# A change to a kernel

A Trainium2 kernel in raw Bass. Each change is traced through the code before it is run; then its result is given, and at the end why.

## The inputs

From the reference program:

~~~python
D_MODEL = 1024
BATCH = 1
SEQ = 2048
DEPTH = 1
D_MIX = D_MODEL
HG_HEADS = 4
HG_DK = 128
HG_DV = 128
HG_WIDTH = HG_HEADS * HG_DV
HG_CHUNK = 64
AT_HEADS = 8
AT_HEAD_DIM = 64
AT_WIDTH = AT_HEADS * AT_HEAD_DIM
DILATED_PATTERNS = ((128, 1), (512, 4), (2048, 16))
ATT_BLOCK = 128
ROPE_THETA = 10000.0
NORM_EPS = 1e-6
IN_SPLITS = (HG_HEADS * HG_DK, HG_HEADS * HG_DK, HG_WIDTH, HG_WIDTH,
             AT_WIDTH, AT_WIDTH, AT_WIDTH, AT_WIDTH)
IN_COLS = sum(IN_SPLITS)
kernel_name = "hgrn2_dilated_attn_parallel_hybrid"
_drawn_inputs = setup_inputs
def setup_inputs(seed: int = 0) -> dict:
    key = jax.random.key(seed)
    ks = jax.random.split(key, 8)
    x = jax.random.normal(ks[0], (BATCH, SEQ, D_MODEL), jnp.float32)
    norm_w = 1.0 + 0.02 * jax.random.normal(ks[1], (DEPTH, D_MODEL), jnp.float32)
    w_in = jax.random.normal(ks[2], (DEPTH, D_MODEL, IN_COLS), jnp.float32) * D_MODEL ** -0.5
    hgrn_lb_logits = 0.5 * jax.random.normal(ks[3], (DEPTH + 1, HG_HEADS * HG_DK), jnp.float32)
    hg_norm_w = 1.0 + 0.02 * jax.random.normal(ks[4], (DEPTH, HG_HEADS * HG_DV), jnp.float32)
    w_out = jax.random.normal(ks[5], (DEPTH, D_MIX, D_MODEL), jnp.float32) * D_MIX ** -0.5
    final_norm_w = 1.0 + 0.02 * jax.random.normal(ks[6], (D_MODEL,), jnp.float32)
    return {"x": x, "norm_w": norm_w, "w_in": w_in, "hgrn_lb_logits": hgrn_lb_logits,
            "hg_norm_w": hg_norm_w, "w_out": w_out, "final_norm_w": final_norm_w}
def setup_inputs(seed=0):
    import zlib
    import numpy as np
    out = dict(_drawn_inputs(seed))
    spreads = {}
    factors = {'norm_w': 4.613, 'hgrn_lb_logits': 2.71, 'hg_norm_w': 7.514, 'final_norm_w': 2.738}
    for name, (base, spread) in spreads.items():
        noise = np.random.default_rng([zlib.crc32(name.encode()), seed]).standard_normal(out[name].shape)
        drawn = base * np.exp(spread * noise) if base else spread * noise
        out[name] = __import__('jax').numpy.asarray(drawn.astype(out[name].dtype))
    for name, factor in factors.items():
        out[name] = (out[name] * factor).astype(out[name].dtype)
    return out
~~~

## The kernel

This version passes the check below. Parts that the changes do not touch are left out, as marked.

~~~python
import itertools
from contextlib import ExitStack
import numpy as np
import concourse.bass as bass
from concourse import mybir
F32 = mybir.dt.float32
F32R = mybir.dt.float32r
I32 = mybir.dt.int32
ALU = mybir.AluOpType
ACT = mybir.ActivationFunctionType
P = 128
SEQ, D = 2048, 1024
# ... lines 13 to 16 left out
AT_BLOCKS = AT_UNITS * 4
AT_TILES = AT_UNITS * 16
# ... lines 19 to 23 left out
NEAR_SLOTS = 3
FAR_SLOTS = 6
# ... lines 26 to 33 left out
BT = SEQ // BLOCKS
CH = BT // P
# ... lines 36 to 52 left out
        tiles = [("T", u, tile + i) for i in range(HG_TILES[u][b])]
# ... lines 54 to 77 left out
def steps_before(kind, step):
    return sum(k == kind for k, _, _ in HG_STEPS[:HG_STEPS.index(step)])
# ... lines 80 to 95 left out
def far_runs(tile):
    runs, kk, many = [], 0, tile // CH % BLOCKS + 1
    while kk < many:
        run = min(many - kk, FAR_SLOTS - far_slot(tile, kk) % FAR_SLOTS)
        runs.append((kk, run))
        kk += run
# ... lines 102 to 104 left out
def build(nc, x, w_groups, w_units, w_out, norm_w, gate_g, lb_logits, final_w, rope, near_mask, far_mask, tri_masks, out):
# ... lines 106 to 109 left out
    wt_dram = nc.dram_tensor("mix_weights", (AT_BLOCKS, 2, 2, BT), F32, kind="Internal").ap()
    stat_dram = nc.dram_tensor("far_stats", (AT_BLOCKS, BT * 4), F32, kind="Internal").ap()
    with ExitStack() as ctx:
# ... lines 113 to 115 left out
        def sem(name):
            return ctx.enter_context(nc.semaphore(name))
        bank = [ctx.enter_context(nc.psum_tensor(f"bank{i}", [P, 512], F32)) for i in range(8)]
        U_HI, U_LO, W_AT, STAGE, IDENT, SG, VG, ROOM_AT, NW = 0, 16384, 32768, 40960, 41984, 42112, 42368, 42880, 57040
# ... lines 120 to 126 left out
        ident = at("ident", IDENT, [P])
# ... lines 128 to 134 left out
            def take(self, *shape):
                n = int(np.prod(shape))
                a = room[:, self.at:self.at + n]
                self.at += n
                assert self.at <= ROOM, self.at
                if len(shape) == 2:
                    a = a.rearrange("p (a b) -> p a b", a=shape[0])
                elif len(shape) == 3:
                    a = a.rearrange("p (a b c) -> p a b c", a=shape[0], b=shape[1])
                return a
# ... lines 145 to 152 left out
        qb, kb, fb, Ab, Rb, Vb = (r.take(BT) for _ in range(6))
        sgq, osq = r.take(BT), r.take(BT)
        base_k, base_q, lev8, lev16, lev32, lev64 = (r.take(BT) for _ in range(6))
# ... lines 156 to 158 left out
        states = [r.take(CH, P) for _ in range(2)]
        tot = {h: r.take(BT // h) for h in (8, 16, 32, 64, 128)}
        vg_blk = [r.take(CH, GC) for _ in range(2)]
# ... lines 162 to 164 left out
        xt = [p.take(D) for _ in range(2)]
        p2 = Room()
        p2.at = (3 * P + 2 * HG_UNITS + 2 + 3 * HG_UNITS + 16 + (HG_UNITS + 1) * P + P)
        xn = [p2.take(D) for _ in range(2)]
        xsq = p2.take(D)
        un = [p2.take(KT_N, P) for _ in range(2)]
        xt += [p2.take(D) for _ in range(2)]
# ... lines 172 to 179 left out
        def take(name, shape, dt=F32):
            where = spot[0]
            spot[0] += int(np.prod(shape))
            assert spot[0] <= NW, spot[0]
            return at(name, where, shape, dt), where
# ... lines 185 to 187 left out
        r1, _ = take("r1", [BT])
        t2, t2_at = take("t2", [BT])
        t3, _ = take("t3", [BT])
        turned = [at("turned0", t1_at, [2, BT], F32R), at("turned1", t2_at, [2, BT], F32R)]
        tab, tab_at = take("tab", [2, BT])
        wide = at("wide", tab_at, [2, BT])
        far_v, _ = take("far_v", [FAR_SLOTS, P])
        near_v, _ = take("near_v", [NEAR_SLOTS, P])
        p_far, _ = take("p_far", [2, BT])
        far_m, _ = take("far_m", [BT])
        gate, _ = take("gate", [BT])
        st_near = [take(f"st_near{s}", [CH, 4])[0] for s in range(2)]
        st_far = [take(f"st_far{s}", [CH, 4])[0] for s in range(2)]
        st_farn = [take(f"st_farn{s}", [CH, 4])[0] for s in range(2)]
        top, ea, eb, den, tsum = (take(s, [CH, 2])[0] for s in ("top", "ea", "eb", "den", "tsum"))
        w16, _ = take("w16", [2, 2, CH])
        u_raw = at("u_raw", U_LO, [KT_N, SEQ])
        wo_hi = [u_hi[:, :, 512 * s:512 * s + 512] for s in range(2)]
        wo_lo = [u_lo[:, :, 512 * s:512 * s + 512] for s in range(2)]
        wo_raw = [u_raw[:, :, 512 * s:512 * s + 512] for s in range(2)]
        strips = iter([U + SEQ * k + D + 512 * z for U in (U_HI, U_LO) for k in range(KT_N) for z in range(2)])
        def late(name, shape, dt=F32):
            where = [next(strips) for _ in range(int(np.prod(shape)) // 512)]
            assert where[-1] - where[0] < D
            return at(name, where[0], shape, dt)
        mT_hi = [late(f"mT_hi{s}", [KT_N, P], F32R) for s in range(2)]
        strip_of_lo = U_HI + SEQ * 2 + D
        mT_lo = [late(f"mT_lo{s}", [KT_N, P], F32R) for s in range(2)]
        xr = [late(f"xr{s}", [D]) for s in range(MX_SLOTS)]
# ... lines 217 to 232 left out
        for i, name in enumerate(("S3", "S4")):
            rows = slice(4 * i, 4 * i + 4)
            parts[name] = (mT_hi[0][:, rows, :], mT_lo[0][:, rows, :], mT_raw[:, rows, :])
# ... lines 236 to 248 left out
        def weights_step(n):
            return 2 if n == AT_BLOCKS - 1 else 1
# ... lines 251 to 271 left out
        lb_cur = sem("lb_cur")
        rs_half, dve_step, pool_step = sem("rs_half"), sem("dve_step"), sem("pool_step")
        a_ready, b_ready, z_ready = sem("a_ready"), sem("b_ready"), sem("z_ready")
        a_read, b_read, th_done = sem("a_read"), sem("b_read"), sem("th_done")
        z_done, roped, qk_hi = sem("z_done"), sem("roped"), sem("qk_hi")
        qk_lo, tab_landed = sem("qk_lo"), sem("tab_landed")
        ks_landed = [sem(f"ks_landed{h}") for h in range(2)]
        qd_landed = [sem(f"qd_landed{h}") for h in range(2)]
        mask_landed, s_ready, s_taken = sem("mask_landed"), sem("s_ready"), sem("s_taken")
        e_done, pt_mm, pt_near_far1 = sem("e_done"), sem("pt_mm"), sem("pt_near_far1")
        pt_far0, pv_mm, o_read = sem("pt_far0"), sem("pv_mm"), sem("o_read")
        nv_landed = [sem(f"nv_landed{s}") for s in range(NEAR_SLOTS)]
        fv_landed = [sem(f"fv_landed{s}") for s in range(2)]
        stat_stored, stat_landed, diff_done = sem("stat_stored"), sem("stat_landed"), sem("diff_done")
        exp_comb, wts_ready, wt_mm = sem("exp_comb"), sem("wts_ready"), sem("wt_mm")
        wt_read, comb_added, comb_done = sem("wt_read"), sem("comb_added"), sem("comb_done")
        comb_stored, wt_stored, wide_landed = sem("comb_stored"), sem("wt_stored"), sem("wide_landed")
        weighed, sin_done, k_first, k_second = sem("weighed"), sem("sin_done"), sem("k_first"), sem("k_second")
        wo_landed = [sem(f"wo_landed{s}") for s in range(8)]
        wo_hi_done, wo_lo_pool, wo_lo_dve = sem("wo_hi_done"), sem("wo_lo_pool"), sem("wo_lo_dve")
        fw_landed, mT_mm, mhi_done = sem("fw_landed"), sem("mT_mm"), sem("mhi_done")
        mlo_done, y_ready, hsum_done = sem("mlo_done"), sem("y_ready"), sem("hsum_done")
        hsq_done, frs_done, fin_done = sem("hsq_done"), sem("frs_done"), sem("fin_done")
        fin_stored = [sem("fin_stored0"), sem("fin_stored1")]
        t_landed, t_made = [sem(f"t_landed{i}") for i in range(4)], sem("t_made")
        t_hi_done, t_lo_done = sem("t_hi_done"), sem("t_lo_done")
        part_hi, part_lo, sum_made, diff_made = sem("part_hi"), sem("part_lo"), sem("sum_made"), sem("diff_made")
        product_done, taken, p5_kept = sem("product_done"), sem("taken"), sem("p5_kept")
        xr_landed = [sem(f"xr_landed{i}") for i in range(MX_SLOTS)]
# ... lines 301 to 313 left out
        def dst_of(piece):
# ... lines 315 to 323 left out
            rows = slice(4 * half, 4 * half + 4)
            if kind == 2:
                return z_hi[:, rows, :], z_lo[:, rows, :], st_
            cols = slice(P * kind, P * kind + P)
            return w_hi[1][:, rows, cols], w_lo[1][:, rows, cols], st_
# ... lines 329 to 348 left out
        def _(sp):
            def after(semaphore, value):
                sp.wait_ge(semaphore, value)
                if not isinstance(value, int):
                    sp.sem_inc(passed_sp, 1)
            def load_piece(n, i):
                if not (isinstance(n, int) and 4 * n + i < 2):
                    after(lo_done, n * 4 + (i - 1))
                sp.dma_start(stage[i % 2][:, :, :],
                             w_groups[bass.ds(n, 1), :, 2 * i:2 * i + 2, :].rearrange("a p k c -> (a p) k c"))\
                    .then_inc(w_landed[i % 2], 16)
            def phase1_store(U, t, values=False):
                if values:
                    after(sig_done, U * 16 + (t + 1))
                    sp.dma_start(v_dram[U - HG_UNITS, t * P:(t + 1) * P, :], vg_tile[t % 2][:, :]).then_inc(vg_stored[t % 2], 16)
                    return
                after(gated, U * 16 + (t + 1))
                sp.dma_start(vg_dram[bass.ds(U, 1), t * P:(t + 1) * P, :].rearrange("a t c -> (a t) c"),
                             vg_tile[t % 2][:, :]).then_inc(vg_stored[t % 2], 16)
            for counted in (q_read, f_read, kt_read, st_ready, out_done0, out_done1, lev_ready, kt_mm,
                            u_mm, osq_done, rs_done, fk_ready, o_mm, out_stored0, out_stored1):
                sp.sem_inc(counted, ONE)
            sp.dma_start(nw[:, :], norm_w).then_inc(const_ready, 16)
            def load_x(t):
                sp.dma_start(xt[t % X_SLOTS], x[t * P:(t + 1) * P, :]).then_inc(x_landed[t % X_SLOTS], 16)
# ... lines 374 to 377 left out
            for i in (2, 3):
                sp.dma_start(first_raw(i), w_groups[0, :, 2 * i:2 * i + 2, :]).then_inc(w_first[i - 2], 16)
            load_x(2)
            load_x(3)
            sp.dma_start(lb_in, lb_logits).then_inc(lb_landed, 16)
            sp.dma_start(g_all, gate_g).then_inc(g_landed, 16)
            sp.dma_start(tri, tri_masks).then_inc(tri_landed, 16)
# ... lines 385 to 392 left out
            def load_vg(u, b):
# ... lines 394 to 396 left out
                sp.dma_start(vg_blk[b % 2], vg_dram[u, b * BT:(b + 1) * BT, :].rearrange("(c t) n -> t c n", c=CH))\
                    .then_inc(vg_loaded[b % 2], 16)
            for kind, u, i in HG_STEPS:
# ... lines 400 to 406 left out
                elif kind == "Z":
                    after((out_done0, out_done1)[i % 2], u * 2 + (i // 2 + 1 + ONE))
                    dst = mixed_dram[i * BT:(i + 1) * BT, u * P:(u + 1) * P]
                    sp.dma_start(dst.rearrange("(c t) n -> t c n", c=CH), vg_blk[i % 2][:, :, P:GC])\
# ... lines 411 to 419 left out
            def load_mixed(t):
                sp.dma_start(mx[t % MX_SLOTS][:, :], mixed_dram[t * P:(t + 1) * P, :]).then_inc(mx_landed[t % MX_SLOTS], 16)
            def load_residual(t):
                sp.dma_start(xr[t % MX_SLOTS][:, :], x[t * P:(t + 1) * P, :]).then_inc(xr_landed[t % MX_SLOTS], 16)
            def load_attended(t):
                sp.dma_start(at_in[t % AT_SLOTS][:, :, :],
                             at_dram.rearrange("(k p) s -> p k s", k=4)[:, :, t * P:(t + 1) * P]).then_inc(at_landed[t % AT_SLOTS], 16)
            def store_output(n):
                v, b = divmod(n, BLOCKS)
                sp.dma_start(at_dram[v * P:(v + 1) * P, b * BT:(b + 1) * BT], wide[:, 0, :]).then_inc(comb_stored, 16)
            def load_table(n):
                sp.dma_start(tab[:, :, :], rope[n % BLOCKS]).then_inc(tab_landed, 16)
            def load_unit_piece(piece):
                v, rest = (0, 4 + piece - HG_PIECES) if piece < HG_PIECES + 2 else divmod(piece - HG_PIECES + 4, 6)
                after(lo_done, piece - 1)
                sp.dma_start(stage[piece % 2][:, :, :].rearrange("p a b -> p (a b)"), w_units[v, rest]).then_inc(w_landed[piece % 2], 16)
            def load_near(T):
                v, t = divmod(T, TILES)
                src = v_dram[v // 2, t * P:(t + 1) * P, (v % 2) * P:(v % 2 + 1) * P]
                sp.dma_start(near_v[:, T % NEAR_SLOTS, :], src.rearrange("(m c) n -> c m n", c=CH))\
                    .then_inc(nv_landed[T % NEAR_SLOTS], 16)
            def load_far(T):
                v, t = divmod(T, TILES)
                for kk, many in far_runs(T):
                    z = far_slot(T, kk) % FAR_SLOTS
                    src = v_dram[v // 2, kk * BT:(kk + many) * BT, (v % 2) * P:(v % 2 + 1) * P]
                    sp.dma_start(far_v[:, z:z + many, :], src.rearrange("(k m c) n -> c m k n", c=CH, m=P)[T % CH])\
                        .then_inc(fv_landed[T % 2], 16)
            def gather_queries(n, h):
                for z in range(2):
                    src = turned[z][32 * h:32 * h + 32, :, :].bitcast(F32).rearrange("p a b -> p (a b)")
                    sp.dma_start(qd[(2 * n + h) % Q_SLOTS][64 * z:64 * z + 64, :, :].bitcast(F32).rearrange("p a b -> p (a b)"),
# ... lines 452 to 457 left out
            sp.dma_start(near_m[:, :], near_mask).then_inc(mask_landed, 16)
            sp.dma_start(far_m[:, :], far_mask).then_inc(mask_landed, 16)
            load_unit_piece(HG_PIECES)
            load_unit_piece(HG_PIECES + 1)
            for t in range(TILES):
# ... lines 463 to 465 left out
                if t in (5, 6):
                    gather_keys(sp, 0, (t - 5,))
# ... lines 468 to 471 left out
            for z in range(2):
                after(vg_stored[z], (DENSE + 1) * 128)
            load_near(0)
            load_near(1)
            load_far(0)
            def load_far_stats(n):
                after(stat_stored, 16 * (n + 1))
                if n >= 2:
                    after(wts_ready, n - 1)
                sp.dma_start(st_farn[n % 2][:, :, :],
                             stat_dram[n].rearrange("(c t w) -> t c w", c=CH, w=4)).then_inc(stat_landed, 16)
            def store_weights(n):
                after(wt_read, n + 1)
                sp.dma_start(wt_dram[n].rearrange("f h (c t) -> (f h c) t", c=CH), wide[0:16, 1, 0:P]).then_inc(wt_stored, 16)
            def widen_weights(n):
                after(wt_stored, 16 * (n + 1))
                after(b_read, min(n + 3, AT_BLOCKS))
                for h in range(2):
                    sp.dma_start(wide[HD * h:HD * h + HD, :, :], wt_dram[n, :, h, :][None, :, :].to_broadcast([HD, 2, BT]))\
                        .then_inc(wide_landed, 16)
            for T in range(AT_TILES):
                n, i = divmod(T, CH)
                v, g = divmod(n, BLOCKS)
                if i == 0 and n >= 1:
                    load_far_stats(n - 1)
                if i == 0 and g >= 1 and v + 1 < AT_UNITS:
                    load_unit_piece(unit_pieces(v + 1)[2 * g - 2])
                    load_unit_piece(unit_pieces(v + 1)[2 * g - 1])
                if i == weights_step(n) and n >= 1:
                    store_weights(n - 1)
                    widen_weights(n - 1)
                if i == 2 and n + 1 < AT_BLOCKS:
# ... lines 504 to 507 left out
                    if g != 3:
                        gather_keys(sp, n + 1, (1,))
                if i == 3 and n + 1 < AT_BLOCKS:
                    after(s_ready, 3 * T + 2)
                    gather_queries(n + 1, 1)
                    if g == 3:
                        after(s_ready, 3 * T + 3)
                        gather_keys(sp, n + 1, (1,))
                if i == 3 and n + 2 < AT_BLOCKS:
                    after(b_read, n + 2)
                    if n >= 1:
                        after(comb_stored, 16 * n)
# ... lines 520 to 534 left out
                if i == weights_step(n) + 1 and n >= 1:
                    after(comb_done, n)
                    store_output(n - 1)
                if i == 3:
                    after(e_done, 4 * T + 4)
                    sp.dma_start(stat_dram[n].rearrange("(i w) -> i w", i=P),
                                 st_far[n % 2][:, :, :].rearrange("p a b -> p (a b)")).then_inc(stat_stored, 16)
                if T == AT_TILES - 5:
                    after(z_ready, AT_BLOCKS)
                    after(comb_stored, 16 * (AT_BLOCKS - 3))
# ... lines 545 to 547 left out
                if T == AT_TILES - 2:
                    sp.dma_start(fw[:, :], final_w).then_inc(fw_landed, 16)
# ... lines 550 to 554 left out
            def store(t):
                after(fin_done, t + 1)
                sp.dma_start(out[t * P:(t + 1) * P, :], sum_of(t)[:, :]).then_inc(fin_stored[t % 2], 16)
# ... lines 558 to 583 left out
            for p in range(2, PAIRS):
# ... lines 585 to 588 left out
                after(comb_stored, 16 * (AT_BLOCKS - 3 + first // CH))
# ... lines 590 to 604 left out
        def _(pe):
            def split_matmuls(dst, lhs_hi, lhs_lo, rhs_hi, rhs_lo, done, pieces=None):
                for k in range(KT_N):
                    if pieces is not None and k % 2 == 0:
                        pe.wait_ge(lo_done, pieces + k // 2 + 1)
# ... lines 610 to 615 left out
            def run(matmuls):
                for _ in matmuls:
                    pass
# ... lines 619 to 632 left out
            def x_transposes(t):
# ... lines 634 to 636 left out
                for k in range(KT_N):
                    last = nc.tensor.transpose(bank[1 + 2 * (t % 2) + k // 4][:, (k % 4) * P:(k % 4 + 1) * P],
                                               xn[t % 2][:, k * P:(k + 1) * P], ident[:, :])
                last.then_inc(xT_done, 1)
            def idle_transposes(many):
                for _ in range(many):
                    nc.tensor.transpose(bank[5][:, 0:P], ident[:, :], ident[:, :])
# ... lines 644 to 647 left out
            for t in range(TILES):
# ... lines 649 to 652 left out
                if t == 0:
                    run(itertools.islice(matmuls, 16))
                    x_transposes(2)
                run(matmuls)
# ... lines 657 to 671 left out
            def scan_block(u, b, beside):
                pe.wait_ge(lev_ready, u * 4 + (b + 1 + ONE))
                pe.wait_ge(kt_read, u * 4 + (b + ONE))
                for c in range(CH):
                    last = nc.tensor.transpose(bank[4][:, c * P:(c + 1) * P], kb[:, c * P:(c + 1) * P], ident[:, :])
                last.then_inc(kt_mm, 1)
                pe.wait_ge(lev_read, u * (4 * LEVELS) + (b * LEVELS + 2))
                for l, (ka, qa) in enumerate(level_ops):
                    for c in range(CH):
                        later = qa[:, c * P:(c + 1) * P].rearrange("p (n s h) -> p n s h", s=2, h=4 << l)[:, :, 1, :] if 0 < l < COMPACT else None
                        for z in range(1 if l >= COMPACT else 2):
                            keys = slice(c * P + 64 * z, c * P + 64 * z + 64)
                            if l == 0:
                                rows, cols, queries_ = z, level_cols(0, c), qa[:, keys]
                            elif l < COMPACT:
                                rows, cols, queries_ = z, level_cols(l, c), later
                            else:
                                rows, cols, queries_ = c % 2, level_cols(l, c // 2), qa[:, c * P + 64:(c + 1) * P]
                            last = nc.tensor.matmul(level_bank(l)[64 * rows:64 * rows + 64, cols], ka[:, keys], queries_, start=True, stop=True)
                    last.then_inc(lev_mm, 1)
                run(itertools.islice(beside, 9))
# ... lines 693 to 700 left out
                run(beside)
# ... lines 702 to 714 left out
            for at_, (kind, u, b) in enumerate(HG_STEPS):
                if kind == "P":
                    if (kind, u, b) not in started:
                        run(queries(u, b))
                    run(forgets(u, b))
# ... lines 720 to 728 left out
                elif kind == "T" and (kind, u, b) not in started:
                    run(value_tile(u, b))
# ... lines 731 to 764 left out
            def filler(kind, n, part):
                for _ in filler_matmuls(kind, n, part):
# ... lines 767 to 790 left out
            def between(T, first, many):
                if T <= AT_TILES - 4:
                    return itertools.chain.from_iterable(filler_matmuls(*f) for f in fillers(T, first, many))
                at_ = 6 * (T - (AT_TILES - 3)) + first - 2
                return itertools.chain.from_iterable(output_matmuls(*f) for f in out_fill[max(at_, 0):at_ + many])
            def mixed_transposes(t):
# ... lines 797 to 805 left out
                for k in range(4):
                    last = nc.tensor.transpose(turn_bank(t)[:, k * P:(k + 1) * P], mx[t % MX_SLOTS][:, k * P:(k + 1) * P], ident[:, :])
# ... lines 808 to 813 left out
            for t in range(TILES):
                run(phase1_tile(DENSE + 1, t, "dense"))
# ... lines 816 to 825 left out
            def scores(T, beside):
# ... lines 827 to 848 left out
                if j == 0:
                    if g == 0 and n >= 1:
                        run(itertools.islice(beside, 5))
                    near_scores(0)
                    far_scores(0)
                    run(itertools.islice(beside, 2))
                    near_scores(1).then_inc(s_ready, 1)
                    far_scores(1)
                else:
                    near_scores(0)
                    near_scores(1).then_inc(s_ready, 1)
                    far_scores(0)
                    far_scores(1)
                for _ in beside:
                    pass
                if j == weights_step(n) and n >= 1:
                    turn_weights(n - 1)
            def turn_near_far0(T):
                g = T // CH % BLOCKS
                lo = 1 if T % TILES == 0 else 0
                pe.wait_ge(e_done, 4 * T + 2)
                pe.wait_ge(pt_near_far1, 2 * T)
                for h in range(2):
                    for kk in range(lo, 2):
                        last = nc.tensor.transpose(bank[4][:, (2 * h + kk) * P:(2 * h + kk + 1) * P],
                                                   p_near[:, h, kk * P:(kk + 1) * P], ident[:, :])
# ... lines 875 to 882 stand in the diff
            def turn_far1(T):
                g = T // CH % BLOCKS
                pe.wait_ge(e_done, 4 * T + 4)
                pe.wait_ge(pt_near_far1, 2 * T + 1)
                for kk in range(g + 1):
                    last = nc.tensor.transpose(bank[4][:, kk * P:(kk + 1) * P], p_far[:, 1, kk * P:(kk + 1) * P], ident[:, :])
                last.then_inc(pt_mm, 1)
            def weigh(T):
                g = T // CH % BLOCKS
                lo = 1 if T % TILES == 0 else 0
                near_o, far_o = 2 * P * (T % 2), 2 * P * (T % 2) + P
# ... lines 894 to 898 left out
                                         start=(kk == lo), stop=(kk == 1))
                pe.wait_ge(pt_far0, T + 1)
                pe.wait_ge(pt_near_far1, 2 * T + 2)
                for kk in range(g + 1):
                    for h in range(2):
                        hs = slice(HD * h, HD * h + HD)
                        last = nc.tensor.matmul(bank[6][hs, far_o:far_o + P], far_v[:, far_slot(T, kk) % FAR_SLOTS, hs], pT[1 + h][:, kk, :],
                                                start=(kk == 0), stop=(kk == g))
                last.then_inc(pv_mm, 1)
            def values_landed(T):
                for s in range(T - 1 if T % TILES else T, T + 1):
                    pe.wait_ge(nv_landed[s % NEAR_SLOTS], 16 * (s // NEAR_SLOTS + 1))
            def outputs_read(T):
# ... lines 912 to 932 stand in the diff
                    run(itertools.islice(pieces, 1))
                    pe.wait_ge(fv_landed[(T - 1) % 2], 16 * far_loads(T - 1))
                    run(itertools.islice(pieces, 1))
                    if T + 1 < AT_TILES:
                        pe.wait_ge(s_taken, 4 * T + 2)
                    run(pieces)
                    weigh(T - 1)
# ... lines 940 to 952 stand in the diff
            weigh(AT_TILES - 1)
            def pair_transposes(p):
                first = PLAIN + 2 * p
                for t in (first, first + 1):
                    pe.wait_ge(mx_landed[t % MX_SLOTS], 16 * (t // MX_SLOTS + 1))
                if p == 0:
                    pe.wait_ge(mlo_done, PLAIN)
                else:
                    pe.wait_ge(part_lo, BLOCKS_OF_PAIR * (p - 1) + 1)
                    pe.wait_ge(sum_made, 2 * p)
                for t in (first, first + 1):
                    for k in range(4):
                        last = nc.tensor.transpose(turn_bank(t)[:, k * P:(k + 1) * P], mx[t % MX_SLOTS][:, k * P:(k + 1) * P], ident[:, :])
                last.then_inc(mT_mm, 2)
            def product(bk, name, w_of, start):
                a_hi, a_lo, _ = parts[name]
# ... lines 969 to 972 left out
                    last = nc.tensor.matmul(bk[:, :], a_lo[:, k, :], b_hi[:, k, :], start=False, stop=(k == 3), skip_group_check=not start)
                last.then_inc(product_done, 1)
            def quarter(k_half, n_half):
                rows = slice(4 * k_half, 4 * k_half + 4)
                return wo_hi[n_half][:, rows, :], wo_lo[n_half][:, rows, :]
            def pair_products(p):
                bx, by, bz = pair_banks(p)
                t1_, t2_, t3_, t4_ = ((t_hi[i], t_lo[i]) for i in range(4))
                mine = BLOCKS_OF_PAIR * p
                if p == 0:
                    pe.wait_ge(hsum_done, 2 * PLAIN - 2)
                elif p == 1:
                    pe.wait_ge(hsum_done, 2 * PLAIN)
                    pe.wait_ge(wt_read, AT_BLOCKS)
                else:
                    pe.wait_ge(taken, PRODUCTS * (p - 1))
                pe.wait_ge(part_lo, mine + 1)
                product(bx, "A11", quarter(0, 0), True)
                if p + 1 < PAIRS:
                    pair_transposes(p + 1)
                pe.wait_ge(part_lo, mine + 2)
                pe.wait_ge(t_lo_done, 1)
                product(bz, "S1", t1_, True)
                pe.wait_ge(part_lo, mine + 5)
                pe.wait_ge(t_lo_done, 2)
                pe.wait_ge(taken, PRODUCTS * p + 1)
                product(bx, "S2", t2_, False)
# ... lines 1000 to 1002 left out
                product(bx, "S3", t3_, False)
                pe.wait_ge(part_lo, mine + 6)
                pe.wait_ge(p5_kept, p + 1)
                product(bz, "S4", quarter(1, 1), False)
                pe.wait_ge(part_lo, mine + 7)
                pe.wait_ge(t_lo_done, 4)
                pe.wait_ge(taken, PRODUCTS * p + 4)
                product(bx, "A22", t4_, False)
            for t in range(1, PLAIN):
                if t + 1 < PLAIN:
                    mixed_transposes(t + 1)
                for half in range(1 if t == 1 else 0, 2):
                    if t == PLAIN - 1 and half == 1:
                        turn_weights(AT_BLOCKS - 1)
                        pair_transposes(0)
                    for k in range(KT_N):
                        run(output_matmuls(t, half, k))
            for p in range(PAIRS):
                pair_products(p)
        @block.scalar
        def _(act):
            def split_hi(n, i, slot):
                if not (isinstance(n, int) and n == 0):
                    act.wait_ge(w_landed[i % 2], n * 32 + 16 * (i // 2))
                elif i < 2:
                    act.wait_ge(w_landed[i], 16)
                else:
# ... lines 1030 to 1032 left out
            def split_unit_hi(piece):
                hi, _, raw = dst_of(piece)
# ... lines 1035 to 1147 left out
            def exp_differences(n):
                act.wait_ge(diff_done, n + 1)
                nc.scalar.activation(ea[:, :, :], ea[:, :, :], ACT.Exp)
                nc.scalar.activation(eb[:, :, :], eb[:, :, :], ACT.Exp).then_inc(exp_comb, 1)
            def load_out_weights(j):
                act.wait_ge(z_ready, AT_BLOCKS - 3 + j // 4)
                rows = slice(2 * (j % 4), 2 * (j % 4) + 2)
                nc.scalar.dma_start(wo_raw[j // 4][:, rows, :], w_out[j // 4, :, rows, :]).then_inc(wo_landed[j], 16)
# ... lines 1156 to 1158 left out
            def out_weights_hi(j):
                act.wait_ge(wo_landed[j], 16)
                rows = slice(2 * (j % 4), 2 * (j % 4) + 2)
                nc.scalar.copy(wo_hi[j // 4][:, rows, :], wo_raw[j // 4][:, rows, :]).then_inc(wo_hi_done, 1)
# ... lines 1163 to 1169 left out
            for T in range(AT_TILES + 1):
# ... lines 1171 to 1186 left out
                if 1 <= n < AT_BLOCKS and i == weights_step(n) - 1:
# ... lines 1188 to 1285 left out
        def _(pool):
# ... lines 1287 to 1305 left out
            nc.gpsimd.memset(ident[:, :], 0.0).then_inc(pool_step, 1)
            nc.gpsimd.memset(half_neg, -0.5).then_inc(pool_step, 1)
            pool.wait_ge(pool_step, 2)
            nc.gpsimd.affine_select(out=ident[:, :], in_=ident[:, :], compare_op=ALU.not_equal, fill=1.0,
# ... lines 1310 to 1365 left out
            def keys_first(n, pieces):
                pool.wait_ge(lo_done, pieces)
# ... lines 1368 to 1371 left out
                if n >= 2:
                    pool.wait_ge(wts_ready, n - 1)
# ... lines 1374 to 1382 left out
            def combine(n):
                pool.wait_ge(wide_landed, 32 * (n + 1))
                pool.wait_ge(o_read, 4 * (n + 1))
                nc.gpsimd.tensor_tensor(wide[:, 0, :], wide[:, 0, :], o_nf[:, 0, :], ALU.mult).then_inc(weighed, 1)
                far = wide[:, 1, :].rearrange("p (m c) -> p m c", c=CH)
                nc.gpsimd.tensor_tensor(far, far, o_nf[:, 1, :].rearrange("p (c m) -> p m c", c=CH), ALU.mult).then_inc(weighed, 1)
                pool.wait_ge(weighed, 2 * n + 2)
                nc.gpsimd.tensor_tensor(wide[:, 0, :], wide[:, 0, :], wide[:, 1, :], ALU.add).then_inc(comb_added, 1)
                pool.wait_ge(z_done, n + 1)
                pool.wait_ge(comb_added, n + 1)
                nc.gpsimd.tensor_tensor(wide[:, 0, :], wide[:, 0, :], gate_of(n), ALU.mult).then_inc(comb_done, 1)
# ... lines 1394 to 1398 left out
            def out_weights_lo(j):
                pool.wait_ge(wo_hi_done, j + 1)
                rows = slice(2 * (j % 4), 2 * (j % 4) + 2)
                nc.gpsimd.tensor_tensor(wo_lo[j // 4][:, rows, :], wo_raw[j // 4][:, rows, :], wo_hi[j // 4][:, rows, :].bitcast(F32),
# ... lines 1403 to 1411 left out
            for T in range(AT_TILES + 1):
# ... lines 1413 to 1425 left out
                if i == weights_step(n) and n >= 1:
# ... lines 1427 to 1466 left out
        def _(dve):
# ... lines 1468 to 1711 left out
                        src, msk, dst = bank[2 + h][:, 0:P * (g + 1)], far_m[:, BT - P * (g + 1):], p_far[:, h, 0:P * (g + 1)]
                    else:
                        src, msk, dst = bank[1][:, h * 2 * P + lo:(h + 1) * 2 * P], near_m[:, lo:], p_near[:, h, lo:]
                    stt = (st_far if far else st_near)[n % 2]
                    nc.vector.tensor_tensor_reduce(out=dst, in0=src, in1=msk, scale=1.0, scalar=3e38, op0=ALU.add, op1=ALU.min,
                                                   accum_out=stt[:, j, h:h + 1]).then_inc(s_taken, 1)
            def take_far0(T):
                g = T // CH % BLOCKS
                dve.wait_ge(pt_mm, 3 * T + 2)
                dve.wait_ge(pv_mm, T)
                nc.vector.tensor_copy(pT[1][:, 0:g + 1, :].rearrange("p a b -> p (a b)"), bank[5][:, 0:P * (g + 1)]).then_inc(pt_far0, 1)
            def differences(n):
                near, far = st_near[n % 2], st_farn[n % 2]
                dve.wait_ge(stat_landed, 16 * (n + 1))
                if n >= 1:
                    dve.wait_ge(wt_mm, n)
                settle()
                tick(tt(top[:, :, :], near[:, :, 0:2], far[:, :, 0:2], ALU.min))
                settle()
                tick(tt(ea[:, :, :], top[:, :, :], near[:, :, 0:2], ALU.subtract))
                tt(eb[:, :, :], top[:, :, :], far[:, :, 0:2], ALU.subtract).then_inc(diff_done, 1)
            def mix_weights(n):
                near, far = st_near[n % 2], st_farn[n % 2]
                dve.wait_ge(exp_comb, n + 1)
                tick(tt(den[:, :, :], ea[:, :, :], near[:, :, 2:4]))
                tick(tt(tsum[:, :, :], eb[:, :, :], far[:, :, 2:4]))
                settle()
                tick(tt(den[:, :, :], den[:, :, :], tsum[:, :, :], ALU.add))
                settle()
                tick(nc.vector.reciprocal(den[:, :, :], den[:, :, :]))
                settle()
                for f, w in enumerate((ea, eb)):
                    last = nc.vector.scalar_tensor_tensor(out=w16[:, f, :, :].rearrange("p h c -> p c h"), in0=w[:, :, :], scalar=0.5,
                                                          in1=den[:, :, :], op0=ALU.mult, op1=ALU.mult)
                last.then_inc(wts_ready, 1)
            def take_weights(n):
                dve.wait_ge(wt_mm, n + 1)
                if n >= 1:
                    dve.wait_ge(comb_stored, 16 * n)
                nc.vector.tensor_copy(wide[0:16, 1, 0:P], bank[5][0:16, 0:P]).then_inc(wt_read, 1)
            def out_weights_lo(j):
                dve.wait_ge(wo_hi_done, j + 1)
                rows = slice(2 * (j % 4), 2 * (j % 4) + 2)
                tt(wo_lo[j // 4][:, rows, :], wo_raw[j // 4][:, rows, :], wo_hi[j // 4][:, rows, :].bitcast(F32), ALU.subtract)\
                    .then_inc(wo_lo_dve, 1)
            def mixed_lo(t):
                dve.wait_ge(mhi_done, t + 1)
                tt(mT_lo[t % 2][:, 4:8, :], at_in[t % AT_SLOTS][:, :, :], mT_hi[t % 2][:, 4:8, :].bitcast(F32), ALU.subtract)
                tt(mT_lo[t % 2][:, 0:4, :].rearrange("p a b -> p (a b)"), turn_bank(t)[:, :],
                   mT_hi[t % 2][:, 0:4, :].rearrange("p a b -> p (a b)").bitcast(F32), ALU.subtract).then_inc(mlo_done, 1)
            def residual(z, q):
                dve.wait_ge(y_ready, 2 * z + q + 1)
                dve.wait_ge(xr_landed[z % MX_SLOTS], 16 * (z // MX_SLOTS + 1))
                cols = slice(512 * q, 512 * q + 512)
                tt(sum_of(z)[:, cols], y_bank(z, q)[:, :], xr[z % MX_SLOTS][:, cols], ALU.add).then_inc(hsum_done, 1)
            rope_a(0)
            rope_first(0)
            rope_second(0)
            queries_keys_lo(0)
            dve.wait_ge(mask_landed, 32)
            dve.wait_ge(vz_ready, (DENSE + 2) * 16)
            for T in range(AT_TILES):
                n, i = divmod(T, CH)
                v, g = divmod(n, BLOCKS)
                if i == 0:
                    restart()
                if i == 0 and n + 1 < AT_BLOCKS:
                    rope_a(n + 1)
                if i == weights_step(n) and n >= 1:
                    take_weights(n - 1)
                if i == 1 and n + 1 < AT_BLOCKS:
                    rope_second(n + 1)
                if T == AT_TILES - 2:
                    mixed_lo(1)
                if i == 2 and n + 1 < AT_BLOCKS:
                    queries_keys_lo(n + 1)
                if T == AT_TILES - 3:
                    mixed_lo(0)
                if i == (1 if n == AT_BLOCKS - 1 else 3):
                    dve.wait_ge(th_done, n + 1)
                    nc.vector.scalar_tensor_tensor(out=gate_of(n), in0=gate_of(n), scalar=1.0, in1=bank[filler_bank("Z", n)][:, :],
                                                   op0=ALU.add, op1=ALU.mult).then_inc(z_done, 1)
                if i == 0 and n >= 2:
                    dve.wait_ge(stat_stored, 16 * (n - 1))
                lows(T, 0)
                if T >= 1:
                    take_far0(T - 1)
                lows(T, 1)
                if i == weights_step(n) - 1 and n >= 1:
                    differences(n - 1)
                if i == 0 and n + 1 < AT_BLOCKS:
                    rope_first(n + 1)
                if i == weights_step(n) - 1 and n >= 1:
                    mix_weights(n - 1)
                if T == AT_TILES - 2:
                    residual(0, 0)
                for j in {AT_TILES - 9: (1,), AT_TILES - 6: (3,), AT_TILES - 5: (5,), AT_TILES - 3: (7,)}.get(T, ()):
                    out_weights_lo(j)
            take_far0(AT_TILES - 1)
            residual(0, 1)
            def finished(z):
                dve.wait_ge(frs_done, z + 1)
                if z == 0:
                    dve.wait_ge(fw_landed, 16)
                h = sum_of(z)
                nc.vector.scalar_tensor_tensor(out=h[:, :], in0=h[:, :], scalar=rs_f[:, z:z + 1], in1=fw[:, :],
                                               op0=ALU.mult, op1=ALU.mult).then_inc(fin_done, 1)
            def combination_lo(i, order):
# ... lines 1820 to 1849 left out
            def take(p, row, half, add, product, order):
                t = PLAIN + 2 * p + row
                dve.wait_ge(product_done, PRODUCTS * p + product)
                if order in (1, 2, 4, 7):
                    dve.wait_ge(xr_landed[t % MX_SLOTS], 16 * (t // MX_SLOTS + 1))
                else:
                    dve.wait_ge(taken, PRODUCTS * p + {3: 1, 5: 4, 6: 2}[order])
                cols = xr[t % MX_SLOTS][:, 512 * half:512 * half + 512]
                tt(cols, add, cols, ALU.add).then_inc(taken, 1)
            def prepared_first(p):
                if p < PAIRS:
                    half_lo(p, "A11")
                    first_sum(p)
            mixed_lo(2)
            for q in range(2):
                residual(1, q)
            differences(AT_BLOCKS - 1)
            finished(0)
            mixed_lo(3)
            mix_weights(AT_BLOCKS - 1)
            residual(2, 0)
            finished(1)
            residual(2, 1)
            combination_lo(0, 1)
            residual(3, 0)
            half_lo(0, "A11")
            first_sum(0)
            second_sum(0)
            half_lo(0, "S1")
            half_lo(0, "A12")
            finished(2)
            residual(3, 1)
            combination_lo(1, 3)
            for name in ("S3", "S2", "S4"):
                half_lo(0, name)
            take_weights(AT_BLOCKS - 1)
            for p in range(PAIRS):
                more = p + 1 < PAIRS
                bx, by, bz = (bk[:, :] for bk in pair_banks(p))
                take(p, 0, 0, bx, 1, 1)
                half_lo(p, "A22")
                for z in ((PLAIN - 1,) if p == 0 else (PLAIN + 2 * p - 2, PLAIN + 2 * p - 1)):
                    finished(z)
                if p == 0:
                    combination_lo(2, 2)
                else:
                    prepared_first(p + 1)
                take(p, 0, 1, bx, 3, 2)
                if p == 0:
                    combination_lo(3, 4)
# ... lines 1900 to 1978 left out
~~~

## The check

Each version is built for the chip and then run in the instruction-level simulator with its race detector on. The run must end, and the outputs must be finite and agree with the reference within bounds. A version can fail by a data race, a semaphore race, a deadlock, NaN or inf, wrong values, a read of memory that it has not written, or a refusal by the build. The simulator fills memory that was never written with NaN and refuses most reads of bytes that still belong to an earlier tile. The race detector takes semaphore waits and drains, with what follows from them, as order. Queue order serves between TensorE's matmuls and transposes, except in the row-tile case below; on another engine it does not order a compute instruction's write after an earlier compute instruction's read, whatever the distance. It also counts as data races, when nothing orders them, two engines on one PSUM bank and 32-partition quadrant, reads included; two matmuls from different row tiles of one tiling mode into one bank and quadrant; and two Pool instructions in which different Q7 cores both read or both write the same 16 partitions, the cores being counted from each operand's start partition. A wait on an engine's compute instruction covers its earlier compute instructions. Most reads of SBUF or PSUM bytes last written under another tensor's name are refused, padding included.

## Change 1, to the kernel above

~~~diff
--- before.py
+++ after.py
@@ -875,8 +875,8 @@
                 last.then_inc(pt_mm, 1)
                 pe.wait_ge(e_done, 4 * T + 3)
                 pe.wait_ge(pt_far0, T)
-                if T >= CH:
-                    pe.wait_ge(wt_read, (T - weights_step(T // CH) + 1) // CH)
+                if T > CH:
+                    pe.wait_ge(wt_read, (T - weights_step(T // CH)) // CH)
                 for kk in range(g + 1):
                     last = nc.tensor.transpose(bank[5][:, kk * P:(kk + 1) * P], p_far[:, 0, kk * P:(kk + 1) * P], ident[:, :])
                 last.then_inc(pt_mm, 1)
@@ -912,21 +912,19 @@
                 pe.wait_ge(o_read, T - 1 if T % CH == 1 else T)
             def turn_weights(n):
                 pe.wait_ge(wts_ready, n + 1)
-                pe.wait_ge(pt_far0, min(4 * (n + 1) + weights_step(n + 1) - 1, AT_TILES))
+                pe.wait_ge(pt_far0, min(4 * (n + 1) + weights_step(n + 1), AT_TILES))
                 nc.tensor.matmul(bank[5][0:16, 0:P], w16[:, :, :, :].rearrange("p f h c -> p (f h c)"), ident[:, :],
                                  start=True, stop=True).then_inc(wt_mm, 1)
             for T in range(AT_TILES):
                 scores(T, between(T, 0, 2))
-                if T >= 1:
-                    turn_near_far0(T - 1)
-                run(between(T, 2, 2))
+                run(between(T, 2, 1))
                 if T >= 1:
                     turn_far1(T - 1)
                 if T == AT_TILES - 3:
                     mixed_transposes(1)
-                pieces = between(T, 4, 2)
+                pieces = between(T, 3, 3)
                 if T >= 1:
-                    run(itertools.islice(pieces, 2))
+                    run(itertools.islice(pieces, 5))
                     values_landed(T - 1)
                     run(itertools.islice(pieces, 1))
                     outputs_read(T - 1)
@@ -940,13 +938,12 @@
                 else:
                     run(pieces)
                     pe.wait_ge(s_taken, 2)
+                turn_near_far0(T)
                 if T == AT_TILES - 4:
                     mixed_transposes(0)
-            run(between(AT_TILES, 0, 2))
-            turn_near_far0(AT_TILES - 1)
-            run(between(AT_TILES, 2, 2))
+            run(between(AT_TILES, 0, 3))
             turn_far1(AT_TILES - 1)
-            run(between(AT_TILES, 4, 4))
+            run(between(AT_TILES, 3, 5))
             values_landed(AT_TILES - 1)
             outputs_read(AT_TILES - 1)
             pe.wait_ge(fv_landed[(AT_TILES - 1) % 2], 16 * far_loads(AT_TILES - 1))
~~~

### Trace

1. The hunks, in order.
 - Hunk 1a, `turn_near_far0`: the guard on bank 5 becomes `T > CH` with `wt_read >= (T - weights_step(T // CH)) // CH`.
 - Hunk 2a, `turn_weights`: the threshold on `pt_far0` rises by one. Bank 5 rows 0:16, semaphores `pt_far0` and `wt_mm`.
 - Hunk 2b, PE loop: `turn_near_far0(T - 1)` after `scores(T)` is removed, and the filler is split 2/1/3 instead of 2/2/2. `islice(pieces, 2)` becomes 5.
 - Hunk 3a: `turn_near_far0(T)` is added after `weigh(T - 1)`, at the end of trip T. Banks 4 and 5, `p_near`, `p_far`, `pt_mm`.
 - Hunk 3b: after the loop, `turn_near_far0(AT_TILES - 1)` is gone and the fillers split 3/5.
 - No hunk touches the scalar, vector or Pool programs.

2. Constants. `BLOCKS` is 4: `divmod(n, BLOCKS)` goes with 16 tiles per unit and `CH = BT // P` = 512/128 = 4. `AT_BLOCKS` = 16 and `AT_TILES` = 64, from 4 units (8 heads, two per unit). `weights_step(n)` is 1 except 2 at n = 15.

3. `pt_mm` numbering. Each tile makes three increments: near, far0, far1. Old PE order was near(T-1), far0(T-1), far1(T-1) inside trip T. New order is near(T-1), far0(T-1) at the end of trip T-1 and far1(T-1) in trip T, then near(T). The sequence of increments is unchanged, so `take_far0`'s `pt_mm >= 3 * T + 2` still names far0 of tile T. This closes.

4. Bank 4: does near(T) overwrite far1(T-1) too soon? The added call waits `pt_near_far1 >= 2 * T`, and far1(T) waits `2 * T + 1`. Near(T) therefore follows the evacuation of far1(T-1), whose transposes were issued earlier in the same trip. The consumer lines on the scalar engine are left out, so their exact place is not checked, but the thresholds agree with the order.

5. Bank 5, far0 side: far0(T) waits `pt_far0 >= T`, which is `take_far0(T - 1)`. On the vector engine that call stands in trip T, between `lows(T, 0)` and `lows(T, 1)`, and it waits `pt_mm >= 3T - 1`, an increment made at the end of PE trip T-1, and `pv_mm >= T - 1`. Since `lows(T, 1)` feeds the exponentials that far0(T) waits for, this order is consistent: scores(T), `lows(T, 0)`, take_far0(T-1), `lows(T, 1)`, exponentials, far0(T).

6. Guard of hunk 1a. `turn_weights(n-1)` is issued in `scores(T)` at T = 4n + weights_step(n), so far0 of that same T now follows it.
 - T = 4: 4 > 4 is false, no wait, and no weights have been turned yet.
 - T = 5: (5 - 1)//4 = 1, the read of the weights of block 0, just turned in scores(5).
 - T = 8: 7//4 = 1; T = 9: 8//4 = 2.
 - T = 61: (61 - 2)//4 = 14; T = 62: 60//4 = 15.
 Every threshold is the number of weight matmuls issued before that far0, so the guard orders bank 5 correctly.

7. Hunk 2a. Before the weights matmul of trip T, the latest far0 in bank 5 is now far0(T-1), so the matmul must wait for `take_far0(T - 1)`. That makes `pt_far0` equal T = 4n + weights_step(n). For `turn_weights(0)` the new line gives min(4 + 1, 64) = 5. As protection of bank 5 that value is right. Question: can the vector engine reach the fifth `take_far0` before it needs the weights matmul?

8. The vector program at T = 5 (n = 1, i = 1). Its loop says, in this order:
 - `if i == weights_step(n) and n >= 1: take_weights(n - 1)`
 - then `rope_second`
 - then `lows(T, 0)`
 - then `if T >= 1: take_far0(T - 1)`.
 `take_weights(0)` begins with `dve.wait_ge(wt_mm, n + 1)`, so it waits `wt_mm >= 1`. Before this point the loop has run `take_far0(0)` at T = 1 through `take_far0(3)` at T = 4, so `pt_far0` is 4. `take_far0(4)`, which makes it 5, lies behind `take_weights(0)` in the same program. The Trainium skill states that the VectorE queue is strict FIFO, so it cannot pass the wait.

9. The PE side at T = 5. `scores(5)` ends with `if j == weights_step(n) and n >= 1: turn_weights(n - 1)`, which executes `pe.wait_ge(pt_far0, 5)` before the matmul carrying `.then_inc(wt_mm, 1)`. That is the only printed increment of `wt_mm`, and `wt_mm` is 0 then. The PE waits for `take_far0(4)`, and the vector engine waits for this matmul. Neither can move. Under the old value, min(4 + 1 - 1, 64) = 4, `take_far0(3)` of vector trip 4 sufficed, so the old pair had no cycle.

10. Could `wts_ready` or another path free it? `wts_ready >= 1` comes from `mix_weights(0)` in vector trip 4 (`i == weights_step(n) - 1`), which is already past. `pt_far0` is incremented in printed code only by `take_far0`, and the count T + 1 that `weigh` expects leaves no room for a second source. The cycle holds.

11. Do trips 0 to 4 complete?
 - Trip 0: after `s_taken >= 2`, `turn_near_far0(0)` needs `e_done` 2 and 3 with zero thresholds elsewhere; scores(0) feed `lows(0, ...)`.
 - Trip 4: far0(4) waits `pt_far0 >= 4`, met by `take_far0(3)` in vector trip 4, whose `pt_mm >= 11` came at the end of PE trip 3. No wait on `wt_read` applies.
 The scalar loop is left out; if it stopped earlier, that would be a hang as well.

12. Remaining places. The filler totals stay 2 + 1 + 3 = 6 per trip and 3 + 5 = 8 at the tail. At T = 61 `between` gives `out_fill[0:0]`, `[0:1]`, `[1:4]`, and at the tail `[16:19]`, `[19:24]`: contiguous. The later `turn_weights(n)` calls repeat the same cycle at each block; the final `turn_weights(15)` is capped at 64 and would be met by the `take_far0(63)` after the vector loop.

13. Weighing. The certain fault is the circular wait at trip 5: PE on `pt_far0 >= 5`, the vector engine on `wt_mm >= 1`. It holds on every schedule and stops the kernel before any attention block is combined. No race or space fault was found ahead of it. The forecast is a deadlock.

Verdict before the run: it deadlocks (chance of passing: 2 in 100).

### Result

The version deadlocked.

~~~text
DeadlockException: Deadlock detected!
simulate(): machine quiescent with 20 timeline(s) still parked — deadlock:
  Core 0: DVE waits for PE, PE waits for DVE.
  Core 0: DVE is stuck at I-16472 (TensorCopy, kernel.py:1748): wt_mm (Sem189) is 0 and must be >= 1. PE I-6123 (Matmult, kernel.py:916) would add 1, but PE is stuck at it; 15 more instructions would add to it.
  Core 0: PE is stuck at I-6123 (Matmult, kernel.py:916): pt_far0 (Sem176) is 4 and must be >= 5. DVE I-16486 (TensorCopy, kernel.py:1719) would add 1, but comes 11 instructions after I-16472, where DV
~~~

## Trying a fix

Steps 8 and 9 found this: DVE in `take_weights(0)` needs `wt_mm` 1 (it is 0), PE in `turn_weights(0)` needs `pt_far0` 5 (it is 4). The message is cut. Bank 5 needs that threshold, so `take_far0(T - 1)` must precede `take_weights` at every weights trip.

~~~diff
--- before.py
+++ after.py
@@ -1776,4 +1776,5 @@
                     rope_a(n + 1)
                 if i == weights_step(n) and n >= 1:
+                    take_far0(T - 1)
                     take_weights(n - 1)
                 if i == 1 and n + 1 < AT_BLOCKS:
@@ -1792,5 +1793,5 @@
                     dve.wait_ge(stat_stored, 16 * (n - 1))
                 lows(T, 0)
-                if T >= 1:
+                if T >= 1 and not (i == weights_step(n) and n >= 1):
                     take_far0(T - 1)
                 lows(T, 1)
~~~

At T = 5, `take_far0(4)` waits for `pt_mm` 14 and `pv_mm` 4, both made in PE trip 4, so `pt_far0` reaches 5 before the wait on `wt_mm`. Each tile is still taken once, 64 in all, and T = 62 follows the same rule. No wait beyond what `take_weights` already implied is added. The risk is a second fault in the left-out scalar or `lows` waits, or in the last trips, that the deadlock hid. Chance of passing: 82 in 100.

The patched version passed the check.

The pass confirms that with `take_far0(T - 1)` ahead of `take_weights(n - 1)` all the weights trips complete, with no second fault behind the deadlock; the patched version was not run on a chip. It cures the fault: bank 5 keeps its threshold and every hunk stays. It gives up, at those trips, running `rope_second` or `lows(T, 0)` ahead of `take_far0(T - 1)`. The last block needed no mending: `take_far0(63)` already stands before `take_weights(15)`.

## Why change 1 failed

An engine cannot pass its own unmet wait: the Trainium skill calls the VectorE queue strict FIFO and has matmuls start and complete in program order. Before the change far0 of the weights trip's previous tile came after the weights matmul, so the lower threshold was enough and its last increment lay one vector trip earlier. A chip would hang as well (not run).

The trace in hindsight. Steps 7 to 9 decided it, and they hold: the raised threshold, the number of `take_far0` calls before `take_weights(0)`, and that call waiting for the blocked matmul. The "15 more instructions" of the message agrees with 16 blocks.

Step 2 inferred `BLOCKS` and the unit count, whose defining lines are left out. Steps 4, 5 and 11 leaned on unseen scalar and `lows` code. The failing run settles that trips 0 to 4 got far enough, since PE stopped at the first weights matmul and DVE at the first `take_weights`, both in trip 5. The cycle at later blocks in step 12 was never reached in the failing version; the patched version ran through all of them, which also bears out the guard of step 6 as sufficient there.

To carry over. When a transpose into a shared PSUM bank is moved earlier on the PE and a semaphore threshold rises to match, count in the vector engine's program where the last required increment stands. If it stands behind a wait on the very matmul that the threshold holds back, and nothing else adds to that semaphore, the two engines deadlock. The same count applies to any two engines and any raised threshold.
